# A change to a kernel

A Trainium2 kernel in raw Bass. Each change is traced through the code before it is run; then its result is given, and at the end why.

## The inputs

From the reference program:

~~~python
D_MODEL = 1024
BATCH = 1
SEQ = 512
DEPTH = 1
GRID_W = 64
CTX_LEN = 256
N_MIXERS = 4
EPS = 1e-6
N_MOD = 6
FNET_GROUPS = 4
FNET_GROUP_DIM = D_MODEL // FNET_GROUPS
NA_HEADS = 16
NA_HEAD_DIM = D_MODEL // NA_HEADS
NA_WIN_ROWS = 8
NA_WIN_COLS = 16
SG_CHUNK = 128
SG_GROUPS = 4
SG_DIM = D_MODEL
SG_GROUP_DIM = SG_DIM // SG_GROUPS
ATT_HEADS = 16
ATT_KV_HEADS = 4
ATT_GROUP = ATT_HEADS // ATT_KV_HEADS
ATT_HEAD_DIM = D_MODEL // ATT_HEADS
ATT_Q_BLOCK = 128
ROPE_THETA = 10000.0
FFN_DIM = 2816
FFN_CONV = 3
MIX_WIDTH = D_MODEL
RWKV_WIDTH = MIX_WIDTH // 2
POOL_WIDTH = MIX_WIDTH - RWKV_WIDTH
HEAD_SIZE = 64
N_HEADS = RWKV_WIDTH // HEAD_SIZE
D_DECAY_LORA = max(32, int(round(1.8 * RWKV_WIDTH ** 0.5 / 32)) * 32)
D_AAA_LORA = max(32, int(round(1.8 * RWKV_WIDTH ** 0.5 / 32)) * 32)
D_GATE_LORA = max(32, int(round(0.6 * RWKV_WIDTH ** 0.8 / 32)) * 32)
POOL_WINDOWS = (2, 4, 8, 16)
N_POOL_GROUPS = len(POOL_WINDOWS)
RWKV_COLS = sum(SPLIT_SIZES[:6])
def setup_inputs(seed=0):
    out = dict(first_inputs(seed))
    for name, value in second_inputs(seed + 1).items():
        if name != "x":
            out[name + "_2"] = value
    return out
def setup_inputs(seed=0):
    import zlib
    import numpy as np
    out = dict(_drawn_inputs(seed))
    spreads = {}
    factors = {'b_mod': 4.217,
     'g_norm_mix': 8.0,
     'g_norm_ffn': 7.515,
     'b_ffn_conv': 38.191,
     'w_lora_up_2': 7.835,
     'a0_2': 4.908,
     'ln_b_2': 8.0,
     'k_k_2': 3.08}
    for name, (base, spread) in spreads.items():
        noise = np.random.default_rng([zlib.crc32(name.encode()), seed]).standard_normal(out[name].shape)
        drawn = base * np.exp(spread * noise) if base else spread * noise
        out[name] = jnp.asarray(drawn.astype(out[name].dtype))
    for name, factor in factors.items():
        out[name] = (out[name] * factor).astype(out[name].dtype)
    return out
~~~

## The kernel

This version passes the check below. Parts that the changes do not touch are left out, as marked.

~~~python
from contextlib import ExitStack
import numpy as np
import concourse.bass as bass
from concourse import mybir
P = 128
T = 512
D = 1024
KT = D // P
F = 2816
FT = F // P
TT_ = T // P
FG = 256
# ... lines 13 to 17 left out
HS = 64
PAIRS = RW // P
# ... lines 20 to 29 left out
SB = 32
NSYS = 2 * NCP
IN_ORDER = [("wa", 0), ("gx", 0), ("k", 0), ("k", 1), ("k", 2), ("k", 3), ("v", 0), ("v", 1), ("r", 0), ("r", 1), ("pool", 0), ("r", 2),
            ("r", 3), ("v", 2), ("v", 3), ("pool", 1), ("pool", 2), ("pool", 3)]
IN_FIRST = {"wa": 1536, "gx": 1600, "k": 512, "r": 0, "v": 1024, "pool": 1696}
IN_STARTS = [IN_FIRST[name] + P * p for name, p in IN_ORDER]
IN_SHIFTED = [unit for unit in IN_ORDER if unit[0] != "pool"]
# ... lines 37 to 52 left out
HALF = T // 2
# ... lines 54 to 68 left out
NCONST = 3 * P + len(WINDOWS) * PADW
# ... lines 70 to 81 left out
BY_COLUMN = 2 * KT - 1
# ... lines 83 to 103 left out
        self.bank, self.AA, self.MBR, self.MK, self.G1, self.BT, self.KT, self.VT = bank, AA, MBR, MK, G1, BT, KT, VT
        self.GH, self.MT, self.TT, self.X, self.S, self.RP = GH, MT, TT, X, S, RP
        self.W = AA[:, :, :].rearrange("q (c h g) k -> q c h (g k)", c=NCP, h=2)
PE_STEPS = (["tV", "tA", "K", "LR", "AV", "G1", "tB", "tK", "W", "GH", "MT", "N", "S1", "RO"]
            + [f"S{c}" for c in range(2, NCH - 1)] + ["Y", "var", "bc"])
VE_STEPS = ["KA", "KR", "LR", "AVb", "G1b", "tK", "Wb", "GHb", "MT", "RP", "y0", "y", "inv", "yn"]
AC_STEPS = (["tV", "tA", "AVa", "G1a", "tB", "Wa", "GHa", "S0", "S1", "bias"] + [f"S{c}" for c in range(2, NCH - 1)]
            + ["sq1", "sq", "sd", "wide"])
PO_STEPS = ["X", "X next", "sum", "out"]
CLEARS = ("TT0", "X0", "TT1", "X1", "MT0", "MT1")
Y_ORDER = [(0, 7), (1, 2), (0, 1), (1, 4), (0, 3), (1, 6), (0, 5), (0, 2), (1, 1), (0, 4), (1, 3), (0, 6), (1, 5), (1, 7)]
def crossed(c, half):
    return half ^ (c & 1)
def place_of(c, half):
    return 2 * crossed(c, half) + c // 2
def cleared_through(name):
    return CLEARS.index(name) + 1
def systems_of(tile, pair):
    half = tile[:, pair // 2 * 2 * NSYS:(pair // 2 + 1) * 2 * NSYS, :].rearrange("q (h p c) t -> q p h c t", h=2, p=2)
    return half[:, pair % 2, :, :, :]
def at(steps, pair, name):
    return pair // 2 * len(steps) + steps.index(name) + 1
def pool_at(pair, name):
# ... lines 127 to 141 stand in the diff
def build(nc, a_vec, a_const, a_mask, a_x, a_xt, a_cs, a_wmod, a_w, a_lora, a_pool, out):
    f32, f32r = mybir.dt.float32, mybir.dt.float32r
    ACT = mybir.ActivationFunctionType
    ALU = mybir.AluOpType
    MUL, ADD, SUB, MAX = ALU.mult, ALU.add, ALU.subtract, ALU.max
    with ExitStack() as ctx:
        lo_edge = (nc.sbuf_base + 63) // 64 * 64
        place = [lo_edge]
        def reserve(n_floats):
            o = place[0]
            place[0] += (4 * n_floats + 31) // 32 * 32
            return o
        def view(name, shape, offset, dt=f32):
            return nc.alloc_sbuf_tensor_at(name, shape, dt, offset=offset)
        def fresh(name, shape, dt=f32):
            return view(name, shape, reserve(int(np.prod(shape[1:]))), dt)
        raw = fresh("raw", [P, RING, D])
        o_whi, o_wlo = reserve(RING * D), reserve(RING * D)
        w_hi = view("w_hi", [P, RING, D], o_whi, f32r)
        w_lo = view("w_lo", [P, RING, D], o_wlo, f32r)
        o_x = reserve(KT * T)
        xT = view("xT", [P, KT, T], o_x)
        o_act = reserve(2 * KT * T)
# ... lines 165 to 176 left out
        const = fresh("const", [P, NCONST])
# ... lines 178 to 180 left out
        ident, ones, bones = const[:, 0:P], const[:, P:2 * P], const[:, 2 * P:3 * P]
        inv_count = const[:, 3 * P:]
# ... lines 183 to 251 left out
        tri_g = view("tri_g", [P, PAIRS * NSYS, SB], o_hid + 42 * t4)
        tri_t = view("tri_t", [P, PAIRS * NSYS, SB], o_hid + 42 * t4)
        tri_m = view("tri_m", [P, SB, SB], o_hid + 32 * t4)
        tri_x = view("tri_x", [P, SB, SB], o_hid + 34 * t4)
        tri_p = view("tri_p", [P, SB * SB // 4], o_tb)
        off = view("off", [P, PAIRS * NSYS, SB], o_acc)
# ... lines 258 to 270 left out
        def triangle_block(copy, p, e):
            r = slice(e * SB, (e + 1) * SB)
            copy(sets[p % 2].TT[r, :, e % 2 * SB:(e % 2 + 1) * SB].rearrange("q (h c) t -> q h c t", h=2), systems_of(tri_t, p)[r]).then_inc(sem("tri_blocks"), 1)
        def over_chunks(tile, n):
            return tile.unsqueeze(1).unsqueeze(1).to_broadcast([tile.shape[0], 2, n, tile.shape[1]])
        ps = ctx.enter_context(nc.psum_tensor("ps", [P, 8, T], f32))
        sems = {}
        def sem(name):
            if name not in sems:
                sems[name] = ctx.enter_context(nc.semaphore(name))
            return sems[name]
# ... lines 282 to 301 left out
        def ffn_sems(s):
# ... lines 303 to 305 left out
            return {n: sem(f"f{s}_{n}") for n in names} | {n: sem(f"f_{n}") for n in ("act_in", "silu", "hid", "hid_hi", "hid_lo")}
        @block.sync
        def _(sp):
# ... lines 309 to 317 left out
            def load_wm(i):
                n, flag, _, before = wm_place[i]
# ... lines 320 to 324 left out
            for i in range(2 * KT):
                load_wm(i)
                if i == 3:
                    sp.dma_start(const[:, :], a_const).then_inc(sem("loaded_once"), 16)
# ... lines 329 to 333 left out
            for i in range(2 * KT, 5 * KT):
# ... lines 335 to 340 left out
                for _ in range(UNITS_BEHIND.get(i, 0)):
# ... lines 342 to 378 left out
            for h in range(2):
                for m in range(KT):
                    sp.wait_ge(sem("y_out"), h * KT + m + 1)
                    sp.dma_start(out[m * P:(m + 1) * P, h * HALF:(h + 1) * HALF], act_out[:, m, h * HALF:(h + 1) * HALF]).then_inc(sem("stored"), 16)
            sp.wait_ge(sem("stored"), 16 * 2 * KT)
        @block.gpsimd
        def _(pool):
# ... lines 386 to 437 left out
            def pooling(g, win):
# ... lines 439 to 443 left out
                pool.wait_ge(sem("in_read"), IN_ORDER.index(("pool", g)) + 1)
                step(nc.gpsimd.tensor_tensor(pool_b[:, PADW:PADW + 1], x[:, 0:1], ones[:, 0:1], MUL))
# ... lines 446 to 457 left out
            def cleared(t):
                nc.gpsimd.memset(t[:, :, :], 0.0).then_inc(sem("cleared"), 1)
# ... lines 460 to 467 left out
            nc.gpsimd.memset(tri_x[:, :, :].rearrange("p t s -> p (t s)")[:, 0:SB * SB:SB + 1], 1.0).then_inc(sem("tri_unit"), 1)
# ... lines 469 to 476 left out
            cleared(sets[0].TT)
            cleared(sets[0].X)
            cleared(sets[1].TT)
            cleared(sets[1].X)
            pool.wait_ge(unit_used, U_OUT)
            cleared(sets[0].MT)
            cleared(sets[1].MT)
# ... lines 484 to 489 left out
            def second_factor(p):
# ... lines 491 to 494 left out
                pool.wait_ge(sem("cleared"), len(CLEARS))
                for e in (0, 2):
                    r = slice(e * SB, (e + 1) * SB)
                    ins = nc.gpsimd.tensor_copy(b.X[r, :, SB:CH].rearrange("q (h c) t -> q h c t", h=2), systems_of(off, p)[r])
# ... lines 499 to 514 left out
            pool.wait_ge(sem("in_read"), len(IN_ORDER))
# ... lines 516 to 533 left out
            for h in range(2):
                x = slice(h * HALF, (h + 1) * HALF)
# ... lines 536 to 541 left out
        def _(act):
            def after(s, n):
                act.wait_ge(s, n)
            def high(u, slot, turn, first=False):
                act.wait_ge(raw_full[slot], 16 * (turn + 1))
# ... lines 547 to 691 left out
            def own_share(name, p, dst):
                i = IN_SHIFTED.index((name, p))
                after(sem("in_read"), IN_ORDER.index((name, p)) + 1)
# ... lines 695 to 727 left out
            def tri_out(pp):
# ... lines 729 to 731 left out
                if pp == 0:
                    for e in range(4):
                        r = slice(e * SB, (e + 1) * SB)
                        ins = nc.scalar.activation(tri_g[r, dst, :].rearrange("q (h n) t -> q h n t", h=2), src[r, :, :, e % 2 * SB:(e % 2 + 1) * SB], ACT.Copy)
# ... lines 736 to 738 left out
                for e in range(2):
                    r = slice(e * CH, e * CH + SB)
                    for x in range(2):
                        q = slice(crossed(x, e) * CH, crossed(x, e) * CH + SB)
                        ins = nc.scalar.activation(off[r, dst, :].rearrange("q (h n x) t -> q h n x t", h=2, x=2)[:, :, :, x, :],
                                                   src[q, :, :, SB:CH].rearrange("q h (n x) t -> q h n x t", x=2)[:, :, :, x, :], ACT.Copy)
                ins.then_inc(sem("tri_read"), 1)
            for i in range(len(IN_STARTS)):
                if U_IN + i + AHEAD < U_OUT:
                    high_n(U_IN + i + AHEAD)
                name, p = IN_ORDER[i]
# ... lines 750 to 788 left out
                    key_square(3)
                    exponentials(2)
                    exponentials(3)
            n_step = [0, 0]
            def triangle_blocks(p, which):
                b = sets[p % 2]
                act.wait_ge(sem("tri_done"), 1)
                act.wait_ge(sem("cleared"), cleared_through(f"TT{p % 2}"))
                if p >= 2:
                    act.wait_ge(tensor_step[p % 2], at(PE_STEPS, p - 2, "GH"))
                for e in which:
                    triangle_block(nc.scalar.copy, p, e)
            def pair(p):
                pe_did, ve_did, ac_did, po_did = step_waits(act, p)
                b = sets[p % 2]
                def did(name, ins):
                    n_step[p % 2] += 1
                    assert at(AC_STEPS, p, name) == n_step[p % 2], name
                    ins.then_inc(scalar_step[p % 2], 1)
                def copy(name, dst, bank, *pattern, **sizes):
                    pe_did(name)
                    src = ps[:, b.bank + bank, :]
                    did(name, nc.scalar.activation(dst, src.rearrange(*pattern, **sizes) if pattern else src, ACT.Copy))
                return pe_did, ve_did, b, did, copy
# ... lines 813 to 829 stand in the diff
                yield
                copy("tB", b.BT[:, :], 2)
                yield
                pe_did("W")
                did("Wa", nc.scalar.activation(b.W[:, 0:2, :, :], ps[:, b.bank + 2, :].rearrange("q (c h t) -> q c h t", c=2, h=2), ACT.Copy))
                yield
                pe_did("GH")
                did("GHa", nc.scalar.activation(b.GH[:, :, 0:4, :], ps[:, b.bank, :].rearrange("q (s g k) -> q g s k", s=4, g=2), ACT.Copy))
            def back(p):
                pe_did, ve_did, b, did, copy = pair(p)
                def state(c):
                    pe_did("N" if c == 0 else f"S{c}")
                    o = c // 2 * HS
                    did(f"S{c}", nc.scalar.activation(b.S[:, c, :], ps[:, b.bank + 2 + c % 2, o:o + HS], ACT.Copy, scale=pchunk[:, p, c:c + 1]))
                state(0)
                yield
                state(1)
                act.wait_ge(sem("prep"), p + 1)
                did("bias", nc.scalar.activation(rBonus[:, p, :], rBonus[:, p, :], ACT.Identity, bias=v("ln_b", p)))
                yield
                for c in range(2, NCH - 1):
                    state(c)
                    yield
                for name, o in (("sq1", 1), ("sq", 0)):
# ... lines 854 to 857 left out
                    did(name, nc.scalar.activation(rK[:, p, :].rearrange("q (c o t) -> q o c t", o=2, t=CH)[:, o, :, :],
                                                   ps[:, b.bank + o, HALF:].rearrange("q (c t) -> q c t", t=CH), ACT.Square))
# ... lines 860 to 870 left out
            def closing():
                assert U_OUT % RING == 3
                act.wait_ge(tensor_step[1], at(PE_STEPS, PAIRS - 1, "N"))
                high_n(U_OUT)
                yield
                act.wait_ge(tensor_step[1], at(PE_STEPS, PAIRS - 1, "RO"))
                high_n(U_OUT + 1)
                yield
                pool_hi(0)
                yield
                act.wait_ge(pool_step[0], pool_at(PAIRS - 2, "out"))
                mix_hi(0)
                yield
                act.wait_ge(pool_step[1], pool_at(PAIRS - 3, "out"))
                mix_hi(1)
                yield
                mix_hi(2)
                yield
                high_n(U_OUT + 2)
                yield
                pool_hi(1)
                pool_hi(2)
                yield
# ... lines 894 to 900 stand in the diff
                squares(sem("x2_new"), sem("x2_sq"), m, sumsq[:, :] if m == 0 else sq_buf[:, m, :])
            def x2_high(m):
                after(sem("act_free"), m + 1)
                after(sem("x2_new"), m + 1)
                nc.scalar.activation(act_hi[:, m, :], xT[:, m, :], ACT.Copy, scale=v("g_ffn2", m)).then_inc(sem("x2_hi"), 1)
            for m in range(KT - 1):
                if m:
                    high_n(U_OUT + m + AHEAD)
                x2_square(m)
            for m in range(KT):
                if m == 2:
                    high_n(U_OUT + KT - 1 + AHEAD)
                x2_high(m)
            x2_square(KT - 1)
            root("x2")
            ffn(2, U_UP2, U_DN2)
            s2 = ffn_sems(2)
            def y_root(h):
                after(sem("y_stat"), h + 2)
                nc.scalar.activation(norms[:, h, 0:2], ps[:, 0, 0:2], ACT.Sqrt, bias=v("eps"), scale=1.0 / D).then_inc(sem("y_sd"), 1)
            def y_widen(h):
                after(sem("y_inv"), h + 2)
                nc.scalar.activation(y_wide[:, h, :, :], norms[:, h, 0:2].unsqueeze(2).to_broadcast([P, 2, P]), ACT.Copy).then_inc(sem("y_wide"), 1)
            after(s2["silu"], 3 * FT)
            nc.scalar.activation(norms[:, 0, 0:1], v("eps"), ACT.Sqrt)
            for h in range(2):
                x = slice(h * HALF, (h + 1) * HALF)
# ... lines 928 to 936 left out
        def _(ve):
# ... lines 938 to 961 left out
            def wm(i):
                vv, k = MOD_ORDER[i // KT], i % KT
                n, flag, turn, _ = wm_place[i]
# ... lines 965 to 967 left out
                after(wm_full[flag], 16 * turn)
# ... lines 969 to 1116 left out
            def next_x(stage, scale, g):
                s, f = ffn_sems(stage), f"f{stage}_"
# ... lines 1119 to 1167 left out
            def normed(name, p):
                i, u = IN_SHIFTED.index((name, p)), IN_ORDER.index((name, p))
                after(unit_used, U_IN + u + 1)
                tt(pads[:, i % 2, 1:T + 1], ps[:, u % 4, :], rstd[:, :], MUL, "in_read")
# ... lines 1172 to 1206 left out
            def pool_input(g):
                i = IN_ORDER.index(("pool", g))
                after(unit_used, U_IN + i + 1)
                tt(pooled[:, g, :], ps[:, i % 4, :], rstd[:, :], MUL, "in_read")
            def tri_right():
                after(sem("tri_mm"), PAIRS)
                src = ps[:, 6:8, :].rearrange("q h (n t) -> q h n t", t=CH)
                for e in range(4):
                    r = slice(e * SB, (e + 1) * SB)
                    chain(nc.vector.tensor_copy(tri_g[r, 2 * NSYS:4 * NSYS, :].rearrange("q (h n) t -> q h n t", h=2), src[r, :, :, e % 2 * SB:(e % 2 + 1) * SB]), "tri_right")
            def triangles():
# ... lines 1218 to 1222 left out
                for u in range(SB - 1):
                    n_t, n_s = SB - 1 - u, u + 1
                    prod = tri_p[:, 0:n_t * n_s].rearrange("p (t s) -> p t s", s=n_s)
                    tt(prod, tri_x[:, u:u + 1, 0:n_s].to_broadcast([P, n_t, n_s]), tri_m[:, u + 1:SB, u:u + 1].to_broadcast([P, n_t, n_s]), MUL)
                    rows = tri_x[:, u + 1:SB, 0:n_s]
# ... lines 1228 to 1231 left out
            def solve_steps(n):
                for _ in range(n):
                    next(solve, None)
            for i, (name, p) in enumerate(IN_ORDER):
# ... lines 1236 to 1246 left out
                else:
                    normed(name, p)
                    if i >= 9:
                        solve_steps(1)
# ... lines 1251 to 1253 left out
                if i == 5:
                    key(0)
                    key(1)
                    raw_removal(1)
                    raw_removal(2)
                if i == 6:
                    key(2)
                    key_norms()
                    raw_removal(3)
                    key(3)
                if i == 8:
                    receptance(0)
                    tri_right()
                if i == 9:
                    solve_steps(1)
                    receptance(1)
                if i in (10, 11, 14, 15):
                    solve_steps(4)
                if i == 12:
                    receptance(2)
                    solve_steps(2)
                if i == 13:
                    receptance(3)
# ... lines 1277 to 1283 stand in the diff
            def pair(p):
                pe_did, ve_did, ac_did, po_did = step_waits(ve, p)
                b = sets[p % 2]
                def did(name, ins):
                    n_step[p % 2] += 1
                    assert at(VE_STEPS, p, name) == n_step[p % 2], name
                    ins.then_inc(vector_step[p % 2], 1)
                def bank(k):
                    return ps[:, b.bank + k, :]
                def by_half(k, first):
                    return ps[:, b.bank + k:b.bank + k + 2, first:first + HALF].rearrange("q o (c t) -> q o c t", t=CH)
                return pe_did, ac_did, b, did, bank, by_half
            def front(p):
                pe_did, ac_did, b, did, bank, by_half = pair(p)
                for name, g in (("KA", 0), ("KR", 1)):
                    pe_did("K")
                    did(name, nc.vector.tensor_tensor(
                        b.MK[:, g, :, :, :], ps[:, b.bank + 2:b.bank + 4, :].rearrange("q h (c g t) -> q h c g t", c=NCP, g=2)[:, :, :, g, :],
                        over_chunks(masks[:, g, :], NCP), MUL))
                yield
                pe_did("LR")
                did("LR", nc.vector.tensor_tensor(b.MBR[:, :, :, :], by_half(0, 0), over_chunks(masks[:, 1, :], NCP), MUL))
                yield
# ... lines 1307 to 1317 stand in the diff
                pe_did("G1")
                did("G1b", nc.vector.tensor_copy(b.G1[:, 2:4, :, :], bank(1).rearrange("q (c h t) -> q c h t", c=2, h=2)))
                yield
                pe_did("tK")
                did("tK", nc.vector.tensor_copy(b.KT[:, :], bank(3)))
                if p == 0:
                    bonus(2)
                    bonus(3)
                yield
                pe_did("W")
                did("Wb", nc.vector.tensor_copy(b.W[:, 2:4, :, :], bank(3).rearrange("q (c h t) -> q c h t", c=2, h=2)))
                yield
                pe_did("GH")
                did("GHb", nc.vector.tensor_copy(b.GH[:, :, 4:8, :], bank(1).rearrange("q (s g k) -> q g s k", s=4, g=2)))
            def back(p):
                pe_did, ac_did, b, did, bank, by_half = pair(p)
                heads = [(slice(h * HS, (h + 1) * HS)) for h in range(2)]
                pe_did("MT")
                after(sem("cleared"), cleared_through(f"MT{p % 2}"))
                for r in heads:
                    ins = nc.vector.tensor_tensor(b.MT[r, :, r].rearrange("q (c o) t -> q o c t", o=2), by_half(0, 0)[r], over_chunks(ident[r, r], NCP), ADD)
                    if r is heads[0]:
                        ins.then_inc(sem("half_made"), 1)
                did("MT", ins)
# ... lines 1342 to 1347 left out
                for name, o in (("y0", 0), ("y", 1)):
                    if o:
                        ac_did("sq1")
                    else:
                        pe_did("Y")
                    did(name, nc.vector.tensor_copy(y.rearrange("q (c o t) -> q o c t", o=2, t=CH)[:, o, :, :], bank(o)[:, HALF:].rearrange("q (c t) -> q c t", t=CH)))
                yield
                ac_did("sd")
                did("inv", nc.vector.reciprocal(norms[:, p, :], norms[:, p, :]))
                yield
                pe_did("bc")
                did("yn", nc.vector.scalar_tensor_tensor(y, y, v("ln_w", p), bank(3), MUL, MUL))
            def mix_lo(p):
                after(sem("mix_hi"), p + 1)
                tt(act_lo[:, p, :], rG[:, p, :], act_hi[:, p, :].bitcast(f32), SUB, "mix_lo")
            def pool_lo(g):
                after(sem("pool_hi"), g + 1)
                stt(act_lo[:, PAIRS + g, :], ps[:, g, :], v("pool_scale", g), act_hi[:, PAIRS + g, :].bitcast(f32), MUL, SUB, "pool_lo")
            def closing():
                pool_lo(0)
                mix_lo(0)
                yield
                mix_lo(1)
                mix_lo(2)
                yield
                pool_lo(1)
# ... lines 1374 to 1380 stand in the diff
                tt(xT[:, m, :], ps[:, m % 4, :], xT[:, m, :], ADD, "x2_new")
            def x2_sum(m):
                after(sem("x2_sq"), m + 1)
                tt(sumsq[:, :], sumsq[:, :], sq_buf[:, m, :], ADD, "x2_sum")
            def x2_low(m):
                after(sem("x2_hi"), m + 1)
                stt(act_lo[:, m, :], xT[:, m, :], v("g_ffn2", m), act_hi[:, m, :].bitcast(f32), MUL, SUB, "x2_lo")
            for m in range(KT - 1):
                x2_new(m)
                if m:
                    x2_sum(m)
            for m in range(KT):
                x2_low(m)
                if m == LOW_FIRST - 1:
                    x2_new(KT - 1)
            x2_sum(KT - 1)
            inverse("x2")
            ffn(2, U_UP2)
            s2 = ffn_sems(2)
            def x_out(h, m):
                x = slice(h * HALF, (h + 1) * HALF)
                after(s2["down_tile"], h * KT + m + 1)
                nc.vector.scalar_tensor_tensor(xT[:, m, x], ps[:, m, x], 0.5, xT[:, m, x], MUL, ADD).then_inc(s2["x_new"], 1)
            def y_inverse(h):
                after(sem("y_sd"), h + 2)
                nc.vector.reciprocal(norms[:, h, 0:2], norms[:, h, 0:2]).then_inc(sem("y_inv"), 1)
            def y_tile(h, m):
                x = slice(h * HALF, (h + 1) * HALF)
                after(sem("y_bc"), h + 2)
                after(s2["x_new"], h * KT + m + 1)
                nc.vector.scalar_tensor_tensor(act_out[:, m, x], xT[:, m, x], v("g_last", m), ps[:, 1 + h, 0:HALF], MUL, MUL).then_inc(sem("y_out"), 1)
# ... lines 1412 to 1428 left out
        def _(pe):
# ... lines 1430 to 1436 left out
            def keep_busy(bank, n):
                for _ in range(n):
                    nc.tensor.matmul(ps[:, bank, 0:3 * P], ones, const[:, 0:3 * P], start=True, stop=True)
            def mod_column(vv, m):
# ... lines 1441 to 1446 left out
                last = nc.tensor.matmul(ps[:, 7, o:o + width], acc_of(vv)[:, m * P:(m + 1) * P], ones[:, 0:width], start=True, stop=True)
# ... lines 1448 to 1481 left out
            n, flag, turn, _ = wm_place[BY_COLUMN]
            after(wm_full[flag], 16 * turn)
# ... lines 1484 to 1487 left out
            keep_busy(DC_BANK, 3)
# ... lines 1489 to 1521 left out
            def stat(s_sum, n, bank=6, sums=sumsq[:, :]):
                after(s_sum, n)
                nc.tensor.matmul(ps[:, bank, :], ones, sums, start=True, stop=True).then_inc(sem("stat"), 1)
            mod_columns(SC2)
            keep_busy(ACC_BANK, 3)
            after(sem("x0_sum"), KT - 1)
            for t in range(TT_):
                last = nc.tensor.matmul(ps[:, 2, t:t + P], sumsq[:, t * P:(t + 1) * P], ones, start=True, stop=True)
            last.then_inc(sem("y_stat"), 1)
            keep_busy(ACC_BANK, 1)
# ... lines 1532 to 1535 left out
            keep_busy(ACC_BANK, 3)
# ... lines 1537 to 1611 left out
            def part(u, kt, m, h, stop):
                x = slice(kt * T + h * HALF, kt * T + (h + 1) * HALF)
                return three(ps[:, m, h * HALF:(h + 1) * HALF], *blk(u % RING, m), hid_hi[:, x], hid_lo[:, x], False, stop, skip_group_check=h == 1)
            def last_tiles(s, u_dn):
# ... lines 1616 to 1626 left out
                for m in range(KT):
# ... lines 1628 to 1631 left out
                    if m == Y_ROOT - 1:
                        after(s["nx_sum"], KT - 1)
                        after(s["x_new"], KT + 1)
                        y_stat([sumsq[:, 0:HALF]])
# ... lines 1636 to 1640 left out
                y_stat([sumsq[:, HALF:T], sq_buf[:, KT - 1, HALF:T]])
                after(s["x_new"], KT + 3)
                y_spread(1)
            def y_stat(parts):
                for t in range(2):
                    for i, sums in enumerate(parts):
                        last = nc.tensor.matmul(ps[:, 0, t:t + 1], sums[:, t * P:(t + 1) * P], ones[:, 0:1], start=i == 0, stop=i == len(parts) - 1)
# ... lines 1648 to 1660 left out
            def decay_product(p):
# ... lines 1662 to 1667 left out
                for k in range(2):
                    r = slice(k * SB, (k + 1) * SB)
# ... lines 1670 to 1715 left out
                    gate_product(1)
                if i == 5:
                    gate_product(2)
                    gate_product(3)
                    key_sums(0)
                if i == 6:
                    key_sums(1)
                if i == 7:
                    for p in range(PAIRS):
                        key_scale(p)
                if i == 8:
                    for p in range(PAIRS):
                        triangle_grams(p)
                if i == 11:
                    bonus_product(0)
                    bonus_product(1)
                if i == 16:
                    bonus_product(2)
                    bonus_product(3)
            for i in range(len(IN_STARTS)):
                if i >= 4:
                    after(sem("in_read"), i - 3)
                unit_by_output(U_IN + i, (U_IN + i) % RING, i % 4, tile_by_tile(s1["nx_lo"]) if i == 0 else None, given_back(s1["down_tile"], LAST_KT) if i == 0 else None)
# ... lines 1739 to 1745 stand in the diff
                b = sets[p % 2]
                def did(name, ins):
                    n_step[p % 2] += 1
                    assert at(PE_STEPS, p, name) == n_step[p % 2], name
                    ins.then_inc(tensor_step[p % 2], 1)
                def bank(k):
                    return ps[:, b.bank + k, :]
                def solved(g, c, o, h):
                    return b.GH[halves[o], g, 2 * place_of(c, o) + h, :]
                def tok(tile, c, q, h):
                    return tile[q, c * P + h * HS:c * P + (h + 1) * HS]
                return ve_did, ac_did, po_did, b, did, bank, solved, tok
            halves = [slice(o * CH, (o + 1) * CH) for o in range(2)]
            heads = [slice(h * HS, (h + 1) * HS) for h in range(2)]
            CHUNKS = [(c, o, slice(c * P + o * CH, c * P + (o + 1) * CH)) for c in range(NCP) for o in range(2)]
            def front(p):
                ve_did, ac_did, po_did, b, did, bank, solved, tok = pair(p)
                def token_major(name, src, k):
                    for c in range(NCP):
                        cols = slice(c * P, (c + 1) * P)
                        last = nc.tensor.transpose(bank(k)[:, cols], src[:, p, cols], ident)
                    did(name, last)
                if p >= 2:
                    pe.wait_ge(vector_step[p % 2], at(VE_STEPS, p - 2, "y"))
# ... lines 1770 to 1780 stand in the diff
                        last = nc.tensor.transpose(bank(1)[:, cols], rA[:, p, cols], ident)
                    else:
                        for o in range(2):
                            first = c * P + o * CH
                            last = nc.tensor.matmul(bank(1)[halves[crossed(c, o)], cols], rA[:, p, first:first + CH], ident, start=True, stop=True)
                did("tA", last)
                yield
                if p >= 2:
                    pe.wait_ge(scalar_step[p % 2], at(AC_STEPS, p - 2, "sd"))
                    pe.wait_ge(vector_step[p % 2], at(VE_STEPS, p - 2, "yn"))
                elif p == 1:
                    after(sem("prep"), 4)
                after(sem("key_in"), p + 1)
                for c, o, cols in CHUNKS:
                    for h, r in enumerate(heads):
                        last = nc.tensor.matmul(bank(2 + h)[halves[o], c * P:(c + 1) * P], rK[r, p, cols], rAR[r, :, p, cols], start=True, stop=True)
                did("K", last)
                yield
                ac_did("tV")
                ac_did("tA")
                for c, o, cols in CHUNKS:
# ... lines 1802 to 1807 stand in the diff
                        for h in range(2):
                            for x in range(2):
                                for row in range(2):
                                    c, col = 2 * n + x, crossed(x, row)
                                    o = (2 * n + h) * width
                                    start = fresh and n == 0 and h == 0
                                    last = nc.tensor.matmul(bank(k + row)[halves[col], o:o + width], lhs(row, c, h), rhs(row, c, h), start=start, stop=True, skip_group_check=not start)
                    return last
                def removal(row, c, h):
                    value = 2 * NCP + 2 * place_of(c, row) + h
                    return b.AA[halves[row], 2 * c + h:value + 1:value - 2 * c - h, :]
                def factor(row, c, h):
                    return b.TT[halves[row], h * NCP + c, :]
                ve_did("KA")
                ve_did("KR")
# ... lines 1823 to 1830 stand in the diff
                chunk_products(0, P, factor, removal, True, [0])
                yield
                did("G1", chunk_products(0, P, factor, removal, True, [1]))
                token_major("tB", rB, 2)
                yield
                token_major("tK", rK, 3)
                yield
                po_did("X")
                ac_did("G1a")
                ve_did("G1b")
                ac_did("tB")
                ve_did("tK")
                did("W", chunk_products(2, P, lambda row, c, h: b.X[halves[row], h * NCP + c, :], lambda row, c, h: b.G1[halves[row], place_of(c, row), h, :], True))
                yield
                ac_did("Wa")
                ve_did("Wb")
                did("GH", chunk_products(0, P, factor, lambda row, c, h: b.W[halves[row], place_of(c, row), h, :], False))
            def back(p):
                ve_did, ac_did, po_did, b, did, bank, solved, tok = pair(p)
                ac_did("GHa")
                ve_did("GHb")
                for c in range(NCP):
                    for o, q in enumerate(halves):
                        for h, r in enumerate(heads):
# ... lines 1855 to 1873 left out
                for c in range(NCP):
                    for lhs, rhs, first in ((lambda o, h: solved(1, c, o, h), lambda o, h: b.MBR[halves[o], h, c, :], True), (lambda o, h: tok(b.VT, c, halves[o], h), lambda o, h: b.MK[halves[o], 1, h, c, :], False)):
                        for o, q in enumerate(halves):
                            for h, r in enumerate(heads):
                                last = nc.tensor.matmul(ps[r, b.bank + o, HALF + c * CH:HALF + (c + 1) * CH], lhs(o, h), rhs(o, h), start=first and c == 0, stop=not first, skip_group_check=c > 0)
# ... lines 1879 to 1886 left out
                for n in range(2 * (NCH - 1)):
                    h, c = Y_ORDER[n]
                    r = heads[h]
                    o = HALF + c // 2 * CH
# ... lines 1891 to 1900 left out
                    last = nc.tensor.transpose(bank(3)[:, t * P:(t + 1) * P], rK[:, p, t * P:(t + 1) * P], ident)
                did("bc", last)
            def out_block(m, k, start, stop):
                u = U_OUT + m
                if start:
                    after(lo_done, u + 1)
                    if m < RING:
                        after(sem("pool_lo"), m + 1)
                    else:
                        after(sem("x2_new"), m - 3)
                if m == 0:
                    after(*((sem("mix_lo"), k + 1) if k < PAIRS else (sem("pool_lo"), k - PAIRS + 1)))
                last = three(ps[:, m % 4, :], *blk(u % RING, k), act_hi[:, k, :], act_lo[:, k, :], start, stop)
                if stop and m < KT - 1:
                    last.then_inc(unit_used, 1)
                return last
            others = [k for k in range(KT) if k != PAIRS - 1]
            def closing():
                after(sem("pooled"), len(WINDOWS))
                pe.wait_ge(vector_step[0], at(VE_STEPS, PAIRS - 2, "yn"))
                for g in range(len(WINDOWS)):
                    nc.tensor.matmul(ps[:, g, :], w_pool[:, g, :], pooled[:, g, :], start=True, stop=True).then_inc(sem("pool_mm"), 1)
                    yield
# ... lines 1924 to 1930 stand in the diff
                for k in others:
                    out_block(m, k, k == 0, False)
                out_block(m, PAIRS - 1, False, True)
            for k in range(KT):
                out_block(KT - 1, k, k == 0, k == KT - 1).then_inc(sem("act_free"), 1)
            ffn(2, U_UP2, U_DN2, tile_by_tile(sem("x2_lo")), lambda: stat(sem("x2_sum"), KT - 1), given_back(sem("act_free"), 1))
def _columns(a):
    return np.asarray(a).reshape(-1, P).T
def _by_output(w):
    return w.reshape(KT, P, -1, P).transpose(2, 1, 0, 3).reshape(-1, P, D)
def _tables():
    l = np.arange(T)
    cos_k, sin_k = np.arange(NCOS), np.arange(NSIN)
    cs = np.concatenate([np.cos(2 * np.pi * (np.outer(l, cos_k) % T) / T), np.sin(2 * np.pi * (np.outer(l, sin_k) % T) / T)], 1)
    cs[:, NCOS] = 0.0
    cs = cs.reshape(TT_, P, NF).transpose(1, 0, 2)
    c = np.arange(FG)
    ang = 2 * np.pi * (np.outer(c, c) % FG) / FG
    norm = 1.0 / np.sqrt(T * FG)
    chan = np.stack([np.cos(ang) * norm, np.sin(ang) * norm]).reshape(2, 2, P, 2, P).transpose(2, 0, 1, 3, 4).reshape(P, D)
    i = np.arange(P)
    inv = np.stack([1.0 / np.minimum(np.arange(PADW) + 1, w) for w in WINDOWS]).reshape(1, -1).repeat(P, 0)
    const = np.concatenate([np.eye(P), np.ones((P, P)), (i[:, None] // HS == i // HS) * 1.0, inv], 1)
# ... lines 1954 to 1958 left out
    return [np.ascontiguousarray(a, dtype=np.float32) for a in (cs, chan, const, mask)]
def kernel(**inputs):
# ... lines 1961 to 1963 left out
    cs, chan, const, mask = _tables()
# ... lines 1965 to 1988 left out
    arrays = {
        "vectors": vec, "constants": const, "masks": mask, "tokens": x, "tokens_by_channel": x.T.reshape(KT, P, T).transpose(1, 0, 2),
# ... lines 1991 to 2000 left out
~~~

## The check

Each version is built for the chip and then run in the instruction-level simulator with its race detector on. The run must end, and the outputs must be finite and agree with the reference within bounds. A version can fail by a data race, a semaphore race, a deadlock, NaN or inf, wrong values, a read of memory that it has not written, or a refusal by the build. The simulator fills memory that was never written with NaN and refuses most reads of bytes that still belong to an earlier tile. The race detector takes semaphore waits and drains, with what follows from them, as order. Queue order serves between TensorE's matmuls and transposes, except in the row-tile case below; on another engine it does not order a compute instruction's write after an earlier compute instruction's read, whatever the distance. It also counts as data races, when nothing orders them, two engines on one PSUM bank and 32-partition quadrant, reads included; two matmuls from different row tiles of one tiling mode into one bank and quadrant; and two Pool instructions in which different Q7 cores both read or both write the same 16 partitions, the cores being counted from each operand's start partition. A wait on an engine's compute instruction covers its earlier compute instructions. Most reads of SBUF or PSUM bytes last written under another tensor's name are refused, padding included.

## Change 1, to the kernel above

~~~diff
--- before.py
+++ after.py
@@ -127,15 +127,16 @@
     return pair // 2 + 1 if name == "X" else pair // 2 * 2 + PO_STEPS.index(name) + 1
 BEFORE_MIX = 3
 LOW_FIRST = 5
-SOLVED = 29
-def in_stages(front, back, closing, order, last_order):
+def in_stages(front, back, closing, orders):
+    fronts = [front(p) for p in range(PAIRS)] + [closing()]
     for s in range(PAIRS + 1):
-        turn = {"f": front(s) if s < PAIRS else closing()}
+        turn = {"f": fronts[s]}
         if s:
             turn["b"] = back(s - 1)
-        for who in order if s < PAIRS else last_order:
-            if who in turn:
-                next(turn[who], None)
+        if s == 0:
+            turn["n"] = fronts[1]
+        for who in orders[s]:
+            next(turn[who], None)
         for who in ("b", "f"):
             for _ in turn.get(who, ()):
                 pass
@@ -813,17 +814,15 @@
             def front(p):
                 pe_did, ve_did, b, did, copy = pair(p)
                 copy("tV", b.VT[:, :], 0)
+                yield
                 copy("tA", b.AA[:, 0:2 * NCP, :], 1, "q (s k) -> q s k", k=HS)
-                if p:
-                    triangle_blocks(p, (0, 1))
-                yield
-                if p:
-                    triangle_blocks(p, (2, 3))
+                yield
+                triangle_blocks(p, (0, 1))
+                yield
+                triangle_blocks(p, (2, 3))
                 yield
                 pe_did("AV")
                 did("AVa", nc.scalar.activation(b.AA[:, 2 * NCP:3 * NCP, :], ps[:, b.bank + 2, 0:HALF].rearrange("q (s k) -> q s k", k=HS), ACT.Copy))
-                if p == 0:
-                    triangle_blocks(p, (0, 1))
                 yield
                 pe_did("G1")
                 did("G1a", nc.scalar.activation(b.G1[:, 0:2, :, :], ps[:, b.bank, :].rearrange("q (c h t) -> q c h t", c=2, h=2), ACT.Copy))
@@ -894,7 +893,7 @@
                 pool_hi(3)
                 act.wait_ge(tensor_step[1], at(PE_STEPS, PAIRS - 1, "Y"))
                 high_n(U_OUT + RING - 1)
-            in_stages(front, back, closing, "fbfbbbfbbfbfbfbbf", "bfbfbfbfbfbfbfbfbbf")
+            in_stages(front, back, closing, ("fffffffnfnf", "ffbbbbfbbfbfbfbbf", "fffbfbbbfbbfbfbfbbf", "fffbfbbbfbbfbfbfbbf", "bfbfbfbfbfbfbfbfbbf"))
             act.wait_ge(pool_step[1], pool_at(PAIRS - 1, "out"))
             mix_hi(PAIRS - 1)
             def x2_square(m):
@@ -1277,7 +1276,7 @@
                     solve_steps(2)
                 if i == 16:
                     solve_steps(3)
-            solve_steps(1)
+            solve_steps(SB)
             after(unit_used, U_OUT)
             after(sem("loaded_masks"), 32)
             n_step = [0, 0]
@@ -1307,11 +1306,6 @@
                 pe_did("AV")
                 did("AVb", nc.vector.tensor_copy(b.AA[:, 3 * NCP:4 * NCP, :], ps[:, b.bank + 3, 0:HALF].rearrange("q (s k) -> q s k", k=HS)))
                 if p == 0:
-                    solve_steps(SB - 1 - SOLVED)
-                    solve_steps(1)
-                    after(sem("cleared"), cleared_through("TT0"))
-                    for e in (2, 3):
-                        triangle_block(nc.vector.tensor_copy, p, e)
                     bonus(0)
                     bonus(1)
                 yield
@@ -1374,7 +1368,7 @@
                 pool_lo(2)
                 yield
                 pool_lo(3)
-            in_stages(front, back, closing, "bfbffffbfbfb", "bbffbfbfb")
+            in_stages(front, back, closing, ("fffffff", "bfbffffbfbfb", "bfbffffbfbfb", "bfbffffbfbfb", "bbffbfbfb"))
             mix_lo(PAIRS - 1)
             def x2_new(m):
                 after(unit_used, U_OUT + m + 1)
@@ -1739,7 +1733,6 @@
                 if i == 0:
                     stat(sem("f1_sum_all"), 1)
                 small_products(i)
-            after(sem("in_read"), len(IN_ORDER))
             n_step = [0, 0]
             def pair(p):
                 _, ve_did, ac_did, po_did = step_waits(pe, p)
@@ -1770,11 +1763,16 @@
                     pe.wait_ge(scalar_step[p % 2], at(AC_STEPS, p - 2, "sq"))
                 elif p == 1:
                     after(sem("prep"), 2)
+                else:
+                    after(sem("in_read"), len(IN_ORDER) - 1)
                 after(sem("centre"), 2)
                 for c in range(NCP):
                     cols = slice(c * P, (c + 1) * P)
                     last = nc.tensor.matmul(bank(0)[:, cols], rV[:, p, cols], cent, start=True, stop=True)
                 did("tV", last)
+                yield
+                if p == 0:
+                    after(sem("in_read"), len(IN_ORDER))
                 for c in range(NCP):
                     cols = slice(c * P, (c + 1) * P)
                     if c % 2 == 0:
@@ -1802,6 +1800,9 @@
                     for h, r in enumerate(heads):
                         last = nc.tensor.matmul(bank(h)[halves[o], c * CH:(c + 1) * CH], rB[r, p, cols], rR[r, p, cols], start=True, stop=True)
                 did("LR", last)
+                if p == 0:
+                    for _ in range(2):
+                        nc.tensor.matmul(bank(0)[:, HALF:], ones, const[:, 0:HALF], start=True, stop=True)
                 yield
                 def chunk_products(k, width, lhs, rhs, fresh, ns=range(NCP // 2)):
                     for n in ns:
@@ -1823,8 +1824,6 @@
                 did("AV", chunk_products(2, HS, lambda row, c, h: b.MK[halves[row], 0, h, c, :], lambda row, c, h: b.VT[halves[row], c * P + h * HS:c * P + (h + 1) * HS], True))
                 yield
                 ve_did("LR")
-                if p == 0:
-                    keep_busy(b.bank, 5)
                 ac_did("AVa")
                 ve_did("AVb")
                 after(sem("tri_blocks"), 4 * (p + 1))
@@ -1924,7 +1923,7 @@
                 for m, k in ((m, k) for m in range(BEFORE_MIX) for k in others):
                     out_block(m, k, k == 0, False)
                     yield
-            in_stages(front, back, closing, "fbfbbfbfbfbfbfbfbfb", "bbfbfbfbfbfbfbffbffffb")
+            in_stages(front, back, closing, ("ffffffffnfnf", "fbbbfbfbfbfbfbfbfb", "ffbfbbfbfbfbfbfbfbfb", "ffbfbbfbfbfbfbfbfbfb", "bbfbfbfbfbfbfbffbffffb"))
             for m in range(BEFORE_MIX):
                 out_block(m, PAIRS - 1, False, True)
             for m in range(BEFORE_MIX, KT - 1):
~~~

### Trace

1. The diff, hunk by hunk.
 - `in_stages` takes one order string per stage, makes all fronts up front, and adds "n" (front(1)) at stage 0. `SOLVED` goes.
 - ACT `front`: a yield between tV and tA; `triangle_blocks` for (0,1) and (2,3) now for every p, before AVa.
 - ACT orders: five strings.
 - VE: `solve_steps(1)` becomes `solve_steps(SB)` ahead of the fronts; the p==0 solve steps, the `cleared` wait and the blocks e=2,3 leave AVb.
 - VE orders: five strings.
 - PE: the global `in_read` wait of 18 goes; tV of p==0 waits 17, tA waits 18.
 - PE: two matmuls into `bank(0)[:, HALF:]` after LR for p==0.
 - PE: `keep_busy(b.bank, 5)` after `ve_did("LR")` goes.
 - PE orders: five strings.

2. Do the staged orders index correctly? PAIRS = RW // P, and Y/closing use pairs up to PAIRS-1. IN_ORDER gives k 0 to 3, so PAIRS is 4 and s runs 0 to 4: five strings, and each engine has five. Stage 0 strings hold only f and n; `turn` has f and n. Later strings hold f and b, both present from s=1. Generators are lazy, so building front(1) early executes nothing. `next(..., None)` tolerates exhaustion. At stage 1, f is the same object fronts[1], already advanced by two. No KeyError; closes.

3. Do the step counters still hold? `did` asserts `at(...) == n_step[p % 2]`. front(1) uses parity 1 and front(0) parity 0, so interleaving cannot disturb either. PE parity 1 starts with tV then tA, as PE_STEPS begins "tV","tA". ACT likewise: AC_STEPS begins "tV","tA". Closes.

4. Can stage 0 deadlock? PE "ffffffffnfnf": tV0, tA0, K, LR, AV, first G1 half, G1+tB, tK, then tV1, W, tA1, GH. ACT "fffffffnfnf": tV0, tA0, blocks 0-1, blocks 2-3, AVa, G1a, tB, then tV1, Wa, tA1, GHa. The PE G1 half waits `tri_blocks >= 4`: ACT supplies all four before AVa, which G1 needs anyway. ACT's blocks wait `tri_done`, which VE reaches through `solve_steps(SB)` before its front, and `cleared` 1 from Pool. The solve loop body runs u = 0..30 and SB = 32 calls drain it, as far as printed; the lines around it are left out. PE tV1 waits `prep >= 2`. VE issues bonus(0), bonus(1) after AVb (needs PE AV) and bonus(2), bonus(3) after tK (needs PE tK), both earlier in PE's queue than tV1. The incrementing code of `prep` is left out, but the same producers precede. ACT reads tV1 after tB and before Wa; PE issues tV1 before W, and W needs G1a and tB, which ACT does before tV1. No cycle appears.

5. Are the four triangle counts right? For p=0 formerly ACT did two and VE two; now ACT does `triangle_block(nc.scalar.copy, ...)` for e = 0..3, giving 4. For p=1 the total is 8, matching `4 * (p + 1)`. The dropped VE `after(sem("cleared"), cleared_through("TT0"))` is matched by ACT's own wait inside `triangle_blocks`. Reads of tri_t by ACT follow `tri_done`. Closes.

6. Is tV of p=0 safe at `in_read >= 17`? Unit i uses bank i % 4; bank(0) for p=0 held unit 16 (17th read), and unit 17 sits in bank 1. If `sets[0].bank` is 0, tV overwrites bank 0 after count 17, and tA overwrites bank 1 after count 18. K goes into banks 2 and 3, units 14 and 15, already read. rV comes from v units 2, 6, 7, 13 and 14 by position, so its readings fall before count 17; the code finishing rV is left out. Nothing printed contradicts the lower count.

7. The added matmuls. In front(0): `did("LR", last)` puts the tensor_step[0] increment on the last LR matmul. Then two `nc.tensor.matmul(bank(0)[:, HALF:], ones, const[:, 0:HALF], start=True, stop=True)` run. Shapes: 128 stationary columns, 256 moving columns, output 256 fp32, columns 256..511 of bank b.bank: legal, and const is loaded. They write all four quadrants of that bank. `start=True` clears only bits; the LR data in columns 0..255 stays, and no later LR matmul adds to it. So values are unharmed.

8. Who else touches that bank meanwhile? VE's next step: `pe_did("LR")` then `nc.vector.tensor_tensor(b.MBR[...], by_half(0, 0), ...)`. `by_half(0, 0)` is `ps[:, b.bank:b.bank + 2, 0:HALF]`: banks b.bank and b.bank+1, all 128 partitions, so bank(0) in every quadrant. Question: is this read ordered after the dummy matmuls? The wait is met by the LR increment, which covers LR and earlier PE instructions only; the dummies are issued after it. VE's preceding waits are for K, earlier still.

9. Is it ordered the other way, the dummies after the read? PE's `ve_did("LR")` stands after the AV products, past the dummies. Between LR and them PE waits only `ac_did("tV")`, `ac_did("tA")`, issued before LR. So neither direction is ordered. The removed `keep_busy(b.bank, 5)` stood after `ve_did("LR")`, where VE's read was done; the replacement stands ahead of it.

10. Do disjoint columns help? The Trainium skill's PSUM page says a TensorE write and a VectorE read on one bank and quadrant collide even at disjoint columns, and asks for a guard by bank × quadrant. The check counts the same pair as a data race. So columns 0..255 against 256..511 give no relief.

11. Remaining places. AV writes bank(2), bank(3) after `ve_did("KA")`, `ve_did("KR")`, guarding the K reads. The early tA1 and tV1 write set 1's banks, whose previous users are guarded by `prep`; those left-out lines decide nothing here.

12. Weighing: counters and orders hold, and no cycle shows. The dummy matmuls against VE's LR read of the same bank have no order on any schedule, being open as soon as LR completes. The forecast is a PSUM bank conflict reported as a data race, with values otherwise intact.

Verdict before the run: it fails with a data race (chance of passing: 4 in 100).

### Result

The version failed with a data race.

~~~text
PsumBankConflict: PSUM bank conflict (core 0): DVE READ(ps) and the earlier PE WRITE(ps) both use PSUM bank 0, partitions 0-31, and nothing orders them: the earlier instruction is PE instruction #4229 and engine DVE is only synchronized with PE instructions through #4227.
Prior Instruction I-6629 :  PE Matmult out=[dt.float32@ps_set+256:[[4096, 128], [1, 256]]] in=[dt.float32@const_60_set:[[448, 128], [1, 256]], dt.float32@const_60_set+128:[[448, 128], [1, 128]]] start_tensor_calc=True stop_tensor_calc=True tile_size=(128, 128) tile_position=(0, 0) 
Current Instruction I-3382 : DVE TensorTensor wait:S[tensor_step0]>=4 out=[dt.float32@MBR0_120_set:[[512, 128], [1, 512]]] in=[dt.float32@ps_set:[[4096, 128], [512, 2], [1, 256]], dt.float32@sumsq_57_set+64:[[512, 128], [0, 2], [0, 4], [1, 64]]] op=AluOpType.mult  update:S[vector_step0]++1
~~~

## Trying a fix

Steps 8 and 9 found this: PE #4229 is one of the two dummies, `tensor_step0` >= 4 is LR, and DVE knows PE only through #4227. A repair must put both dummies before LR's increment; after `ac_did("tV")`, bank 0 has no pending reader.

~~~diff
--- before.py
+++ after.py
@@ -1797,11 +1797,11 @@
                 ac_did("tV")
                 ac_did("tA")
+                if p == 0:
+                    for _ in range(2):
+                        nc.tensor.matmul(bank(0)[:, HALF:], ones, const[:, 0:HALF], start=True, stop=True)
                 for c, o, cols in CHUNKS:
                     for h, r in enumerate(heads):
                         last = nc.tensor.matmul(bank(h)[halves[o], c * CH:(c + 1) * CH], rB[r, p, cols], rR[r, p, cols], start=True, stop=True)
                 did("LR", last)
-                if p == 0:
-                    for _ in range(2):
-                        nc.tensor.matmul(bank(0)[:, HALF:], ones, const[:, 0:HALF], start=True, stop=True)
                 yield
                 def chunk_products(k, width, lhs, rhs, fresh, ns=range(NCP // 2)):
~~~

The dummies now follow ACT's read of tV, and VE's wait for LR covers them because they precede the marked matmul. LR writes columns 0 to 255 afterwards with `start=True`, so no value changes, and the yield and step counts stay. The remaining risk is a fault the first one hid in the later stages: early tV and tA of pair 1 rest on left-out lines about `prep`. The printed orders show none, so a pass is likely. Chance of passing: 86 in 100.

The patched version passed the check.

The run confirms that with both dummies ahead of LR the conflict is gone and nothing hidden shows; the patched version was not run on a chip. It cures the fault. It gives up filler between LR and AV: LR now queues behind it. "A repair must put both dummies before LR's increment" is too strong: behind `ve_did("LR")`, where `keep_busy(b.bank, 5)` stood, also orders them. The lower `in_read` count was not tested alone.

## Why change 1 failed

Two engines on one PSUM bank and 32-partition quadrant need an order whatever columns they use; the stated check and the Trainium skill's PSUM page both give this rule. An increment on a matmul covers that matmul and the earlier ones, never those issued behind it.

Before the change, `keep_busy(b.bank, 5)` was protected by `ve_did("LR")` in front of it. A chip is at risk too: the page reports a collision error and wrong reads for this pair when they overlap.

The trace in hindsight. Steps 7 to 10 decided it, by the real cause. Step 2 is false for VectorE: "already advanced by two"; its stage 0 order `"fffffff"` has no n, so its front(1) starts fresh at stage 1, while TensorE and ScalarE advance it by two. Step 6 is false in "v units 2, 6, 7, 13 and 14": in `IN_ORDER` v stands at 6, 7, 13 and 14, and position 2 is k. Step 9 misplaces two waits in "Between LR and them PE waits only": both `ac_did` waits stand before LR, and no wait stands between LR and the dummies. None of these touches the finding. Step 4 on `prep` and on the solve loop's drain, step 6 on rV's finish and step 11 on set 1's banks rested on left-out lines. The patched version keeps the orders, counts and lower `in_read` wait, so the check accepts those together.

To carry over. When matmuls are moved or added, filler included, check which semaphore increment they follow: one issued behind the increment that releases another engine's access to the same PSUM bank and quadrant is unordered with that access, even at disjoint columns, unless a wait that covers that access stands in front of it.
